# Hybrid block: modulated norm, rotary attention, gated linear recurrence, output projection

A Trainium2 kernel in Tile, and a series of changes to it. Each change is traced through the code, then its result is given.

The kernel normalises 1024 rows of `x`, transposes them into eight 128-feature chunks, and applies a scale and shift derived from `c` before the projections, the attention, the recurrence and the output product. In the opening part the transposes go through PSUM banks, `out_of` copies them into `xT`, and `hi_parts` and `lo_parts` write each chunk as a high and a low part for three-term products. The four groups in `starts` accumulate eight chunks each, while `modulate` and `scales_of` prepare the scale and shift of one chunk after another. `tc.manual_schedule` keeps TensorE, ScalarE, VectorE, GpSimd and SP in code order there, and the recorded reads and writes of each tile supply the waits between engines. At the end `finish` adds `x`, normalises by the root of the mean square, multiplies by `fg_bc` and stores, with the last 128 rows cut into three slices.

## The inputs

The reference program's inputs, by name, type and shape:

~~~text
x: float32 [1, 1024, 1024]
c: float32 [1, 1024]
positions: int32 [1, 1024]
w_ada: float32 [1, 1024, 3072]
b_ada: float32 [1, 3072]
norm_g: float32 [1, 1024]
w_in: float32 [1, 1024, 6656]
attn_sinks: float32 [1, 16]
conv_w: float32 [1, 4, 1024]
conv_b: float32 [1, 1024]
rg_wa: float32 [1, 4, 256, 256]
rg_ba: float32 [1, 1024]
rg_wx: float32 [1, 4, 256, 256]
rg_bx: float32 [1, 1024]
rg_lambda: float32 [1, 1024]
w_attn_proj: float32 [1, 1024, 1024]
w_rnn_proj: float32 [1, 1024, 1024]
w_out: float32 [1, 1024, 1024]
final_g: float32 [1024]
~~~

## The kernel

This version passes the check below. Parts that the changes do not touch are left out, as marked.

~~~python
import math
from contextlib import ExitStack, nullcontext
from itertools import chain
import numpy as np
import concourse.bass as bass
import concourse.tile as tile
from concourse import mybir
from concourse.masks import make_identity
from concourse._compat import with_exitstack
F32 = mybir.dt.float32
F32R = mybir.dt.float32r
U32 = mybir.dt.uint32
I32 = mybir.dt.int32
BF16 = mybir.dt.bfloat16
AF = mybir.ActivationFunctionType
ALU = mybir.AluOpType
AX = mybir.AxisListType
PSUM = bass.MemoryType.PSUM
P = 128
S = 1024
D = 1024
KC = 8
HALF = 512
NH = 16
NG = 4
EPS = 1e-6
ROT = 16
THETA = 500000.0
PK_C, PK_BSH, PK_BSC, PK_NG, PK_CW, PK_CB, PK_BA, PK_BX, PK_LAM = (
    0, 8, 16, 24, 32, 64, 72, 80, 88)
PK_N = 96
# ... lines 32 to 37 left out
SL = [slice(0, HALF), slice(HALF, S)]
XT = 12
DIAG = 0, 2, 4
KEEP_BUSY = 4
@with_exitstack
def tile_hybrid_block(ctx, tc, x, pk, rows, posr, posi, c_row, w_ss, w_gate, w_main, w_v,
                      w_g, w_ap, w_rp, w_out, out):
    nc = tc.nc
    V, A, G, T = nc.vector, nc.scalar, nc.gpsimd, nc.tensor
    def dma(dst, src, eng=nc.sync):
        dst, src = (a.bitcast(F32) if a.dtype == F32R else a for a in (dst, src))
        return eng.dma_start(dst, src)
    def f32(ap):
        return ap.bitcast(F32)
    def f32r(ap):
        return ap.bitcast(F32R)
    def pool(st, name, bufs=1, **kw):
        return st.enter_context(tc.tile_pool(name=name, bufs=bufs, reuse_waits="tile", **kw))
    const = ctx.enter_context(tc.tile_pool(name="const", bufs=1))
    w_ctx = ExitStack()
    wp = w_ctx.enter_context(tc.tile_pool(name="wp", bufs=1, side="right"))
    pb_ctx = ExitStack()
    pb = pb_ctx.enter_context(tc.tile_pool(name="pb", bufs=1, space=PSUM, side="right"))
    bk = [pb.tile([P, HALF], F32, name=f"bk{i}")[:] for i in range(4)]
    psm_ctx = ExitStack()
    psm = pool(psm_ctx, "psm", bufs=2, space=PSUM)
    pk_t = const.tile([P, PK_N], F32, name="pk_t")
    ident = const.tile([P, P], F32, name="ident")
    sp8 = const.tile([P, 8], F32, name="sp8")
    rbig = const.tile([P, S], BF16, name="rbig")
    def pcol(base, i):
        return pk_t[:, base + i:base + i + 1]
    def load_half(src):
        t = wp.tile([P, HALF], F32, tag="r", name="r", bufs=6)
        dma(t[:] if len(src.shape) == 2 else t[:].rearrange("p (a t) -> p a t", a=2), src)
        return t[:]
    def slot():
        return (wp.tile([P, HALF], F32R, tag="wh", name="wh", bufs=5),
                wp.tile([P, HALF], F32R, tag="wl", name="wl", bufs=5))
    def cast(dst, src, scale=1.0):
        if scale == 1.0:
            A.copy(dst[0][:], src)
        else:
            A.activation(dst[0][:], src, AF.Copy, scale=scale)
    def rest(dst, src, scale=1.0):
        if scale == 1.0:
            V.tensor_tensor(out=dst[1][:], in0=src, in1=f32(dst[0][:]), op=ALU.subtract)
        else:
            V.scalar_tensor_tensor(out=dst[1][:], in0=src, scalar=scale, in1=f32(dst[0][:]),
                                   op0=ALU.mult, op1=ALU.subtract)
    def split(dst, src, scale=1.0):
        cast(dst, src, scale)
        rest(dst, src, scale)
        return dst
    def load_w(src, scale=1.0):
        t = [load_half(src[:, SL[i]]) for i in range(2)]
        return [split(slot(), t[i], scale) for i in range(2)]
# ... lines 95 to 107 left out
    hba = ctx.enter_context(tc.tile_pool(name="hba", bufs=1))
    h_ctx = ExitStack()
    hb = h_ctx.enter_context(tc.tile_pool(name="hb", bufs=1))
    b12_ctx = ExitStack()
    b12 = b12_ctx.enter_context(tc.tile_pool(name="b12", bufs=1, side="right"))
    hh, hl, full = [], [], {}
    for kc in range(KC):
        for lst, nm in ((hh, "hh"), (hl, "hl")):
            if kc < 4:
                a = hba.tile([P, HALF], F32R, name=f"{nm}a{kc}")
                b = b12.tile([P, HALF], F32R, name=f"{nm}b{kc}")
                lst.append([a[:], b[:]])
            else:
                a = hb.tile([P, S], F32R, name=f"{nm}{kc}")
                lst.append([a[:, SL[0]], a[:, SL[1]]])
                full.setdefault(kc, []).append(a[:])
    xx = b12_ctx.enter_context(tc.tile_pool(name="xx", bufs=1, side="right"))
    hx = h_ctx.enter_context(tc.tile_pool(name="hx", bufs=4))
    xall = [hx.tile([P, 2, S], F32, tag="X", name="xT") for i in range(3)]
    xall.append(xx.tile([P, 2, S], F32, name="xT3"))
    xT = [xall[kc % 4][:, kc // 4, :] for kc in range(KC)]
    def mm_k(ps, w, kc, terms="hl", xh=hh, xl=hl):
        h, l = w[kc // 4]
        c0 = (kc % 4) * P
# ... lines 132 to 135 left out
        for ww, xx in prods:
            for hf in range(2):
                mm = T.matmul(ps[hf], ww, xx[kc][hf],
                              start=(kc == 0 and ww is w_h and xx is xh),
                              stop=(kc == KC - 1 and xx is xl))
        return mm
    def new_ps():
        t = psm.tile([P, 1024], F32, tag="main", name="pmain")
        return [t[:, SL[0]], t[:, SL[1]]]
    order = ExitStack()
    ET = mybir.EngineType
    order.enter_context(tc.manual_schedule(engines={ET.PE, ET.Activation, ET.DVE, ET.Pool,
                                                    ET.SP}))
    starts = [new_ps(), new_ps(), bk[2:], bk[:2]]
    N_ST = len(starts)
    START = (0, 1, 34, 35)
    with ExitStack() as st:
        sp = st.enter_context(tc.tile_pool(name="start", bufs=1, side="right"))
        c_row_t = [wp.tile([P, HALF], F32, tag="ws", name="c_row_t", bufs=3)[0:1, :]
                   for _ in range(2)]
        for i in range(2):
            dma(c_row_t[i], c_row[:, SL[i]], A)
        posr_t = sp.tile([P, 65], I32, name="posr_t")
        dma(posr_t[:], posr, G)
        invf_t = posr_t[:, 64:65].bitcast(F32)
        make_identity(nc, ident)
        xt, wada = [], {}
        for i in range(8):
            t = sp.tile([P, D], F32, tag="xt", name="xt", bufs=XT)
            dma(t[:], x[i * P:(i + 1) * P, :])
            xt.append(t)
        dma(pk_t[:], pk)
        def load_ss(kc):
            for a in (0, 1):
                wa_t = sp.tile([P, D], F32, tag="xt", name="wada", bufs=XT)
                dma(wa_t[:], w_ss[a * D + kc * P:a * D + (kc + 1) * P, :])
                wada[kc, a] = wa_t
        sw = [[None, None] for _ in starts]
        raw = {}
        def load_s(c, i):
            raw[c, i] = load_half(w_main[START[c]][:, SL[i]])
        def cast_s(c, i, eng=A):
            sw[c][i] = slot()
            if eng is G:
                G.tensor_copy(sw[c][i][0][:], raw[c, i])
            else:
                cast(sw[c][i], raw[c, i])
        def rest_s(c, i):
            rest(sw[c][i], raw[c, i])
        for c in (2, 3):
# ... lines 186 to 197 left out
        for kc in range(5, KC):
            load_ss(kc)
        rv = [load_half(w_v[i // 2][:, SL[i % 2]]) for i in range(4)]
        one_row = sp.tile([1, P], F32, name="one_row")
        warm = sp.tile([P, 1], F32, name="warm")
        V.memset(one_row[:], 1.0)
        zero = rbig[:, :HALF]
        V.memset(zero, 0.0)
        def turn_array(n):
            for i in range(n):
                T.matmul(bk[i % 2], zero[:, 0:P], zero, start=True, stop=True)
        V.memset(warm[:], 1.0)
        A.activation(warm[:], warm[:], AF.Sqrt)
        c_bc = sp.tile([P, D], F32, name="c_bc")
        psc = starts[0]
        turn_array(12)
        for hf in range(2):
            T.matmul(psc[hf], one_row[:], c_row_t[hf], start=True, stop=True)
        turn_array(2)
        mods = sp.tile([P, 16], F32, name="mods")
        gsc = sp.tile([P, 8], F32, name="gsc")
        shf = sp.tile([P, 8], F32, name="shf")
        bng = sp.tile([P, 8], F32, name="bng")
        def modulate(kc, which=(0, 1)):
            for a in which:
                jk = sp.tile([P, D], BF16, tag="junk2", name="jk")
                V.scalar_tensor_tensor(out=jk[:], in0=wada[kc, a][:], scalar=1.0, in1=c_bc[:],
                                       op0=ALU.mult, op1=ALU.mult,
                                       accum_out=mods[:, a * 8 + kc:a * 8 + kc + 1])
        def scales_of(kc):
            A.activation(shf[:, kc:kc + 1], mods[:, kc:kc + 1] if kc else bk[0][:, 0:1],
                         AF.Identity, bias=pcol(PK_BSH, kc))
            A.activation(gsc[:, kc:kc + 1], mods[:, 8 + kc:9 + kc], AF.Identity,
                         scale=pcol(PK_NG, kc), bias=bng[:, kc:kc + 1])
        def tiny(name, n=64):
            return sp.tile([P, n], F32, name=name)
        def rnd(name, src, unit, n=64):
            m = 1.5 * 2.0 ** 23 * unit
            t = tiny(name, n)
            G.tensor_scalar(out=t[:], in0=src, scalar1=m, scalar2=m, op0=ALU.add,
                            op1=ALU.subtract)
            return t
        def pair_of(name, a, b, op=ALU.subtract, n=64):
            t = tiny(name, n)
            G.tensor_tensor(out=t[:], in0=a, in1=b, op=op)
            return t
        trn = sp.tile([P, 2, 64], F32, name="trn")
        trf = trn[:].rearrange("p a t -> p (a t)")
        def angles():
            posf, ang = tiny("posf"), tiny("ang")
            G.tensor_copy(posf[:], posr_t[:, 0:64])
            yield 1
            G.tensor_scalar(out=ang[:], in0=posf[:], scalar1=invf_t, scalar2=None,
                            op0=ALU.mult)
            yield 1
            units = (2.0 ** 20, 2.0 ** 9, 2.0 ** -3)
            cons = [_split_const(u) for u in units]
            sums, tmp = [tiny(n) for n in ("sa", "sb", "sc_")], tiny("tmp")
            left = ang
            for i, unit in enumerate(units):
                piece = rnd(f"t{i}", left[:], unit)
                yield 1
                left = pair_of(f"a{i}", left[:], piece[:])
                yield 1
                for which, t in enumerate(sums):
                    k = float(cons[i][which] / unit)
                    o = t if i == 0 else tmp
                    G.tensor_scalar(out=o[:], in0=piece[:], scalar1=k, scalar2=None,
                                    op0=ALU.mult)
                    yield 1
                    if i:
                        G.tensor_tensor(out=t[:], in0=t[:], in1=tmp[:], op=ALU.add)
                        yield 1
            sa, sb, sc_ = sums
            ra = rnd("ra", sa[:], 1.0)
            yield 1
            fa = pair_of("fa", sa[:], ra[:])
            yield 1
            tt = pair_of("tt", fa[:], sb[:], ALU.add)
            yield 1
            rt = rnd("rt", tt[:], 1.0)
            yield 1
            ft = pair_of("ft", tt[:], rt[:])
            yield 1
            G.tensor_scalar(out=tmp[:], in0=left[:], scalar1=1.0 / (2.0 * math.pi),
                            scalar2=None, op0=ALU.mult)
            yield 1
            G.tensor_tensor(out=sc_[:], in0=sc_[:], in1=tmp[:], op=ALU.add)
            yield 1
            G.tensor_tensor(out=trn[:, 1, :], in0=ft[:], in1=sc_[:], op=ALU.add)
            yield 1
            G.tensor_scalar(out=trn[:, 0, :], in0=trn[:, 1, :], scalar1=0.25, scalar2=None,
                            op0=ALU.add)
            yield 1
            r2 = rnd("r2", trf, 1.0, 128)
            yield 1
            G.tensor_tensor(out=trf, in0=trf, in1=r2[:], op=ALU.subtract)
            yield 1
            G.tensor_scalar(out=trf, in0=trf, scalar1=2.0 * math.pi, scalar2=3.1415925,
                            op0=ALU.mult, op1=ALU.min)
            yield 1
            G.tensor_scalar(out=trf, in0=trf, scalar1=-3.1415925, scalar2=None, op0=ALU.max)
            yield 1
        ss = tiny("ss", 8)
        rr = tiny("rr", 8)
        junk_t = wp.tile([P, HALF], F32, tag="ws", name="junk", bufs=3)
        def square(i):
            A.activation(junk_t[:].bitcast(BF16), xt[i][:], AF.Square, accum_out=ss[:, i:i + 1])
        def mean(i):
            V.tensor_scalar(out=rr[:, i:i + 1], in0=ss[:, i:i + 1], scalar1=1.0 / D, scalar2=EPS,
                            op0=ALU.mult, op1=ALU.add)
        def root(i):
            A.activation(rr[:, i:i + 1], rr[:, i:i + 1], AF.Sqrt)
        def scaled(i):
# ... lines 312 to 316 left out
            else:
                dg[i] = sp.tile([P, P], F32, tag="dg", name="dg", bufs=2)
# ... lines 319 to 322 left out
        def flip(i):
            for kc in range(KC):
                c0 = kc // 4 * 256 + i % 2 * P
                o = banks[i // 2 % 2][kc % 4][:, c0:c0 + P]
                x_ = xt[i][:, kc * P:(kc + 1) * P]
                if i not in DIAG:
                    T.transpose(o, x_, ident[:])
                else:
                    T.matmul(o, x_, dg[i][:], start=True, stop=True)
        def out_of(j, p, eng):
            src = banks[j % 2][p].rearrange("p (a t) -> p a t", a=2)
            dst = xall[p][:, :, j * 256:(j + 1) * 256]
            if eng is A:
                A.copy(dst, src)
            else:
                V.tensor_copy(dst, src)
        def hi_parts(kc, between=lambda: None):
            kw = dict(scale=gsc[:, kc:kc + 1], bias=shf[:, kc:kc + 1])
            if kc < 4:
                for hf in range(2):
                    A.activation(hh[kc][hf], xT[kc][:, SL[hf]], AF.Identity, **kw)
            else:
                A.activation(full[kc][0], xT[kc], AF.Identity, **kw)
            between()
            A.activation(xT[kc], xT[kc], AF.Identity, **kw)
        angle = angles()
        def turn(n=100):
            for _ in range(n):
                if next(angle, 0) == 0:
                    break
# ... lines 353 to 375 left out
        for p in range(4):
            out_of(2, p, A)
        flip(7)
        for k in range(KC):
            T.matmul(bk[0][:, 0:1], wada[0, 0][:, k * P:(k + 1) * P], pcol(PK_C, k),
                     start=(k == 0), stop=(k == KC - 1))
        for i in range(KEEP_BUSY):
            T.matmul(bk[1], zero[:, 0:P], zero, start=True, stop=True)
        for c in (2, 3):
            cast_s(c, 0, G)
        cast_s(0, 0)
        turn()
        modulate(0, (1,))
        for p in range(2):
            out_of(3, p, A)
        scales_of(0)
        hi_parts(0, lambda: cast_s(1, 0))
        for c in (2, 3, 0):
            rest_s(c, 0)
        modulate(1)
        csn = sp.tile([P, 3, 64], F32, name="csn")
        def lo_parts(kc):
            if kc < 4:
                for hf in range(2):
                    V.tensor_tensor(out=hl[kc][hf], in0=xT[kc][:, SL[hf]],
                                    in1=f32(hh[kc][hf]), op=ALU.subtract)
            else:
                V.tensor_tensor(out=full[kc][1], in0=xT[kc], in1=f32(full[kc][0]),
                                op=ALU.subtract)
        def first(kc, terms, cs=range(N_ST)):
            for c in cs:
                h, l = sw[c][kc // 4]
                c0 = (kc % 4) * P
                for t_ in terms:
                    ww, xh = {"h": (h, hh), "w": (l, hh), "l": (h, hl)}[t_]
                    for hf in range(2):
                        T.matmul(starts[c][hf], ww[:, c0:c0 + P], xh[kc][hf],
                                 start=(kc == 0 and t_ == "h"), stop=(kc == KC - 1 and t_ == "l"))
        def chunks(kc, terms="hwl", cs=range(N_ST)):
            for c in cs:
                first(kc, terms, (c,))
        for t_ in "hw":
            first(0, t_, (2, 3, 0))
        scales_of(1)
        def more():
            out_of(3, 2, A)
            out_of(3, 3, A)
        hi_parts(1, more)
        rest_s(1, 0)
        for t_ in "hw":
            first(1, t_, (2, 3, 0))
        for t_ in "hw":
            for kc in range(2):
                first(kc, t_, (1,))
        lo_parts(0)
        modulate(2)
        scales_of(2)
        hi_parts(2)
        lo_parts(1)
        first(0, "l")
        first(1, "l")
        first(2, "h")
        modulate(3)
        scales_of(3)
        hi_parts(3)
        lo_parts(2)
        cast_s(0, 1)
        first(2, "wl")
        modulate(4)
        scales_of(4)
        hi_parts(4)
        lo_parts(3)
        rest_s(0, 1)
        chunks(3)
        A.activation(csn[:, 0:2, :].rearrange("p a t -> p (a t)"), trf, AF.Sin)
# ... lines 451 to 471 left out
    nh = [hn.tile([P, S], F32R, name=f"nh{i}") for i in range(KC)]
# ... lines 473 to 484 left out
    def make_operands(i):
        nl = hx.tile([P, 2, S], F32R, tag="X", name="nl")
# ... lines 487 to 494 left out
    W = {}
    rope_ctx = ExitStack()
    rpp = pool(rope_ctx, "rope")
    ctab = rpp.tile([P, S], F32, name="ctab")
    stab = rpp.tile([64, S], F32, name="stab")
    G.memset(ctab[64:128, :], 1.0)
    W["mgt"] = const.tile([P, P], U32, name="mgt")
    mf = rpp.tile([P, HALF], F32, tag="rh", name="mf", bufs=2)[:, :P]
# ... lines 503 to 510 left out
    def blk(w=HALF):
        return stp.tile([P, HALF], F32, tag="c", name="c", bufs=5)[:, :w]
    def to_k(r0, b, th):
        return [(k_d[r:r + P, 4 * th:4 * th + 4, b, :], P) for r in (r0, r0 + 2 * P)]
    def to_q(g):
        def of(r0, b, th):
            r = slice(r0 + 2 * P * b, r0 + 2 * P * b + P)
            return [(q_d[g][2 * th:2 * th + 2, r, :].rearrange("m p t -> p m t"), 256)]
# ... lines 519 to 532 left out
    def rope_b(src, th, dst, r0=P):
        t = {}
        def f1():
            t["h"] = rpp.tile([P, HALF], F32R, tag="rh", name="rhi", bufs=2)
            A.copy(t["h"][:], src())
        def f2():
            t["l"] = rpp.tile([P, HALF], F32R, tag="rl", name="rlo", bufs=2)
# ... lines 540 to 544 left out
    def now(*lists):
        for steps in zip(*lists):
            for st_ in steps:
                st_[3]()
    class Load:
        pe = act = dve = 0.0
    def put(st_):
        Load.act = max(Load.act, Load.pe) + st_[1]
        Load.dve = max(Load.dve, Load.pe) + st_[2]
        st_[3]()
# ... lines 555 to 570 left out
        def f():
            t.append(W["slot"])
            return W["slot"] >= t[0] + d
        return f
    def at_slot(t, *steps):
        for i, st_ in enumerate(steps):
            for one in st_ if isinstance(st_, list) else [st_]:
                fixed.setdefault(t + i, []).append(one)
    SLOT, GATE = 2.75, 5.5
    def product(ps, w, b, first=True):
        h, l = w
        for kc in range(4):
# ... lines 583 to 587 left out
    class Pair:
        def __init__(self, c, sinks, scale=1.0):
            self.c, self.sinks, self.scale = c, sinks, scale
        def place(self, s, par, last):
# ... lines 592 to 598 left out
            def tsum(dst, a, b, op):
                def f():
                    R[dst] = wp.tile([P, HALF], F32, tag="ws", name="ws", bufs=3)[:]
                    V.tensor_tensor(out=R[dst], in0=R[a], in1=R[b], op=op)
                return "D", 0, 0.69, f
            def hi(n):
                def f1():
                    O[n] = slot()
                    cast(O[n], R[n], sc)
                return "A", 0.62, 0, f1
            def lo(n):
                return "D", 0, 0.69, lambda: rest(O[n], R[n], sc)
            SUB, ADD = ALU.subtract, ALU.add
# ... lines 612 to 619 left out
            T_ = {}
            def keep(n, src):
                def f():
                    T_[n] = stp.tile([P, HALF], F32, tag=n, name=n)
                    A.copy(T_[n][:], src)
# ... lines 625 to 630 left out
                def f():
                    T_[n] = out_()
                    V.tensor_tensor(out=T_[n], in0=a(), in1=b(), op=SUB)
# ... lines 634 to 641 left out
                def add():
                    V.tensor_tensor(out=T_["u2"][:], in0=T_["u2"][:], in1=self.banks[3], op=ADD)
# ... lines 644 to 658 left out
    def flush():
        while behind:
            behind.pop(0)()
    def tanh_steps(dst, j, th, s):
        t = {}
        def f1():
            t["t"] = blk()
            A.activation(t["t"], s(), AF.Tanh, scale=0.5)
            store(dst[j][:, SL[th]], t["t"])
# ... lines 668 to 691 left out
    def place(pairs):
        for i, p in enumerate(pairs):
            p.place(7 * i, i % 2, i == len(pairs) - 1)
# ... lines 695 to 719 left out
    def open_rnn():
        rope_ctx.close()
        W["rn"] = pool(rn_ctx, "rnn")
    def xr_sinks(hb):
        xr = {}
        def row(ic):
            if "rn" not in W:
                open_rnn()
            if ic not in xr:
                xr[ic] = W["rn"].tile([P, S + 3], F32, tag="xa", name="xr", bufs=2)
                G.memset(xr[ic][:, 0:3], 0.0)
            return xr[ic]
        def copy(ic):
            return lambda s: [("A", 0.58, 0, lambda: A.copy(row(ic)[:, 3:3 + HALF], s()))]
        def half(ic):
            return lambda: row(ic)[:, 3 + HALF:3 + S]
        def conv(ic):
            def add(s):
                c, t = 2 * hb + ic, {}
                x_ = xr[ic]
                def base():
                    t["xc"] = W["rn"].tile([P, S], F32, tag="xc", name="xc", bufs=2)
# ... lines 742 to 747 left out
                def hi():
                    t["h"] = W["rn"].tile([P, S + 3], F32R, tag="xa", name="xch", bufs=2)
                    A.copy(t["h"][:, :S], t["xc"][:])
                def lo():
                    t["l"] = W["rn"].tile([P, S], F32R, tag="xcl", name="xcl", bufs=2)
# ... lines 753 to 755 left out
                taps = [("D", 0, 1.28, lambda k=k: tap(k)) for k in (2, 1, 0)]
                waiting[1].extend([[("A", 1.06, 0, base)], slots(1), *[[t_] for t_ in taps]])
                load0, split0 = gate_weights(hb, 0)
                if ic == 1:
                    waiting[1].append(load0)
                waiting[1].extend([slots(1), [("A", 1.06, 0, hi)], slots(1),
                                   [("D", 0, 1.22, lo)]])
                if ic == 1:
                    waiting[1].extend(split0 + [lambda: start_gates(hb)])
            return add
        def c12(s):
            return []
# ... lines 768 to 775 left out
        def f0():
            t["r"] = load_half(w_g[2 * hb + oc])
        def f1():
            t["w"] = slot()
            cast(t["w"], t["r"])
# ... lines 781 to 785 left out
    def ask(hb, oc):
        if ("g", (hb, oc)) not in W and (hb, oc) not in gq:
            gq.append((hb, oc))
        return ("g", (hb, oc)) in W
# ... lines 790 to 816 left out
        def free():
            one = Load.act if group[0][1] else Load.dve
            return not end or end[0] <= max(one, Load.pe) + 0.2
        def note(st_):
            def f():
                st_[3]()
                end[:] = [Load.act if st_[1] else Load.dve]
            return (*st_[:3], f)
        return [free, [note(st_) for st_ in group]]
    def extra():
# ... lines 827 to 831 left out
        for which in range(2):
            ps = psm.tile([P, 1024], F32, tag="main", name="pgate")
# ... lines 834 to 844 left out
    def after_gates(hb, oc):
        c, t = 2 * hb + oc, {}
        other = {"rz": "xcl", "it": "xcl", "th": "xa", "av": "xa"} if c == KC - 1 else {}
        def tl(n, tag=None, dt=F32):
            if n in other:
                w = S + 3 if other[n] == "xa" else S
                t[n] = W["rn"].tile([P, w], F32, tag=other[n], name=n, bufs=2)[:, :S]
            elif other:
                t[n] = t[tag] if dt == F32 else f32r(t[tag])
            else:
                t[n] = W["rn"].tile([P, S], dt, tag=tag or n, name=n)
            return t[n][:]
        def a1():
            A.activation(tl("rz"), W["g", (hb, oc)][0][:], AF.Sigmoid, bias=pcol(PK_BA, c))
        def a2():
            A.activation(tl("it"), W["g", (hb, oc)][1][:], AF.Sigmoid, bias=pcol(PK_BX, c))
        def d1():
            V.scalar_tensor_tensor(out=t["rz"][:], in0=t["rz"][:], scalar=sp8[:, c:c + 1],
                                   in1=rbig[:], op0=ALU.mult, op1=ALU.max)
        def d2():
            V.tensor_tensor(out=t["it"][:], in0=t["it"][:], in1=W["xc", hb, oc][2][:],
                            op=ALU.mult)
        def a3():
            A.activation(tl("th"), t["rz"][:], AF.Tanh)
        def a4():
            A.activation(tl("av"), t["rz"][:], AF.Exp, scale=-1.0)
        def a5():
            A.activation(t["rz"][:], t["av"][:], AF.Square)
        def d3():
            V.scalar_tensor_tensor(out=t["th"][:], in0=t["rz"][:], scalar=1.0, in1=t["th"][:],
                                   op0=ALU.add, op1=ALU.mult)
        def a6():
            A.activation(t["th"][:], t["th"][:], AF.Sqrt, scale=2.0 ** 20)
# ... lines 878 to 881 left out
        def d5():
            V.tensor_tensor_scan(out=t["rz"][:], data0=t["av"][:], data1=t["it"][:],
                                 initial=0.0, op0=ALU.mult, op1=ALU.add)
        def d6():
            V.tensor_tensor(out=t["rz"][:], in0=t["rz"][:], in1=t["gg"][:], op=ALU.mult)
        def a7():
            A.copy(tl("yh", "av", F32R), t["rz"][:])
            dma(yh_d[c], t["yh"][:], G if c == KC - 1 else nc.sync)
# ... lines 890 to 898 left out
    def decay():
        gm = pool(rope_ctx, "gm", side="right")
        t = {}
        def load():
            t["pos"] = gm.tile([P, S], I32, name="pos")
            dma(t["pos"][:], posi.to_broadcast([P, S]), G)
        def reset():
            V.tensor_scalar(out=rbig[:], in0=t["pos"][:], scalar1=0.0, scalar2=200.0,
                            op0=ALU.is_equal, op1=ALU.mult)
        def tiny(n):
            t[n] = gm.tile([P, 8], F32, name=n)
            return t[n][:]
        lam = pk_t[:, PK_LAM:PK_LAM + 8]
        def lam_a():
            A.activation(tiny("lam_u"), lam, AF.Abs)
            A.activation(t["lam_u"][:], t["lam_u"][:], AF.Exp, scale=-1.0)
# ... lines 915 to 935 left out
    def v_prep(g):
        t = {}
        vpp = W["vpp"]
        def f0():
            t["v"] = vpp.tile([P, 8, 64], F32, tag="v32", name="v32")
            dma(t["v"][:], v_d[:, :, g, :], G)
        def f1():
            t["d"] = vpp.tile([P, 8, 64], F32, tag="d32", name="d32")
# ... lines 944 to 946 left out
        def f2():
            for n_ in ("vs", "dv"):
                t[n_] = vpp.tile([P, 8, P], F32R, tag=n_, name=n_)
# ... lines 950 to 961 left out
    U = {}
    def open_attn():
# ... lines 964 to 971 left out
        W["sink"] = W["pp"].tile([P, NH], F32, name="sink", bufs=1)
# ... lines 973 to 975 left out
    def load_kq(m):
        g, t0 = m // 4, (m % 4) * 256
        ks = W["kq"].tile([P, 3, 2, P], F32R, tag="ks", name="ks")
# ... lines 979 to 982 left out
        qs = W["kq"].tile([P, 4, 256], F32R, tag="qs", name="qs")
        dma(qs[:], q_d[g][m % 4].rearrange("(a j) t -> a j t", j=4))
        U["kq", m] = ks, qs
    def load_v(m):
        g, n0 = m // 4, (m % 4) * 2
        vd = at.tile([P, 2, 2, P], F32R, tag="vd", name="vd", bufs=2)
# ... lines 989 to 994 left out
    def sink(u):
        px = U["p", u] = W["pp"].tile([P, 4, P + 1], F32, tag="p", name="p")
        gs = slice(u // 8 * 4, u // 8 * 4 + 4)
        G.tensor_copy(px[:, :, P:P + 1], W["sink"][:, gs].unsqueeze(2))
    def scores(u):
# ... lines 1000 to 1003 left out
        s_full = psx.tile([P, 1024], F32, tag="s", name="s_ps")
# ... lines 1005 to 1010 left out
        sm = W["pp"].tile([P, 2, 4], F32, tag="small", name="small", bufs=4)
# ... lines 1012 to 1014 left out
    def maxima_a(u):
        s_ps, px, sm = U["s", u]
        A.copy(px[:, :, 0:P], s_ps[:, :, P:])
# ... lines 1018 to 1038 left out
    def transposed(u):
        px = U.pop(("s", u))[1]
        pt = psx.tile([P, 4, P], F32, tag="t", name="pt")
# ... lines 1042 to 1044 left out
    def split_a(u):
        phc = at.tile([P, 4, P], F32R, tag="phc", name="phc")
        A.copy(phc[:], U["t", u][0][:])
        U["t", u].append(phc)
    def split_d(u):
        pt, phc = U.pop(("t", u))
        plc = at.tile([P, 4, P], F32R, tag="plc", name="plc")
        V.tensor_tensor(out=plc[:], in0=pt[:], in1=f32(phc[:]), op=ALU.subtract)
        U["m", u] = phc, plc
    def masks(u):
        phc, plc = U["m", u]
        ms = []
        if u % 8:
            for s_, tag in ((phc, "phm"), (plc, "plm")):
                d_ = W["yo"].tile([P, 4, P], F32R, tag=tag, name=tag)
# ... lines 1060 to 1064 left out
    def values(u):
# ... lines 1066 to 1070 left out
        pv = psx.tile([P, 4 * P], F32, tag="v", name="pv")
# ... lines 1072 to 1077 left out
    def join_a(u):
        pvv = U["pv", u][0]
        ob = W["yo"].tile([P, 2, P], F32, tag="ob", name="ob")
# ... lines 1081 to 1083 left out
    def join_d(u):
        g, n = u // 8, u % 8
        pvv, ob = U.pop(("pv", u))
        if n % 2 == 0:
            W["yq"] = W["yo"].tile([P, 2, 256], F32, tag="yq", name="yq", bufs=3)
# ... lines 1089 to 1094 left out
    def load_r(e):
        src = w_rp[e] if e < KC else w_ap[e - KC]
        R[e] = [load_half(src[:, SL[i]]) for i in range(2)]
    later_a, later_d = [], []
    def prep_r(e, i):
        def f1():
            O[e, i] = slot()
            cast(O[e, i], R[e][i])
# ... lines 1103 to 1106 left out
    def do_later():
        for todo in (later_a, later_d):
            while todo:
                todo.pop(0)()
    def load_y(c):
# ... lines 1112 to 1118 left out
        h_ = W["yp"].tile([P, S], F32R, tag="Y", name="yh")
        l_ = W["yp"].tile([P, S], F32R, tag="Y", name="yl")
# ... lines 1121 to 1124 left out
    def rp_steps():
# ... lines 1126 to 1128 left out
        rp_acc.extend(psr.tile([P, S], F32, name=f"rp{i}") for i in range(2))
# ... lines 1130 to 1136 left out
        def finish(c):
            def f():
                flush()
                t = W["tout"].tile([P, S], F32, tag="rp", name="rp32")
# ... lines 1141 to 1165 left out
    AH, AL = [], []
    def a_alloc():
        for g in range(NG):
            for lst, nm in ((AH, "ah"), (AL, "al")):
                if lst is AL and g == 3:
                    t = [W["hpool"].tile([P, HALF], F32R, name="al6", bufs=1)]
                    t += [wp.tile([P, HALF], F32R, tag="ws", name="al7", bufs=3)
                          for i in range(3)]
                    lst.append([[t[2 * a + i][:] for i in range(2)] for a in range(2)])
                else:
                    t = W["hpool"].tile([P, 2, S], F32R, tag="H", name=nm)
                    lst.append([[t[:, a, t_] for t_ in SL] for a in range(2)])
                    U[nm, g] = t
    def load_gq(m):
        g, t0 = m // 4, (m % 4) * 256
        t = load_half(ga_d[g][m % 4])
        U["gq", m] = t.rearrange("p (a t) -> p a t", a=2)
# ... lines 1183 to 1185 left out
        def f1():
            gq = U.pop(("gq", m))
            V.tensor_tensor(out=y[:], in0=y[:], in1=gq, op=ALU.mult)
# ... lines 1189 to 1202 left out
    C_GA, C_XR, C_GR, C_MA, C_MR = 10, 18, 26, 34, 42
    MA = [Pair(C_MA + 2 * g, tanh_sinks(sma_d[2 * g:2 * g + 2], False)) for g in range(NG)]
    MR = [Pair(C_MR + 2 * g, tanh_sinks(smr_d[2 * g:2 * g + 2], False, g == NG - 1))
          for g in range(NG)]
    GA = [Pair(C_GA + 2 * g, tanh_sinks(ga_d[g], True)) for g in range(NG)]
    GR = [Pair(C_GR + 2 * g, tanh_sinks(sgr_d[2 * g:2 * g + 2], True)) for g in range(NG)]
    XR = [Pair(C_XR + 2 * h, xr_sinks(h)) for h in range(4)]
    Q = [Pair(2 + 2 * g, rope_q(g), 0.125) for g in range(NG)]
    pairs = [Q[0], Q[1], MA[1], Q[2], Q[3], XR[0], GR[0], GR[1], XR[1], MA[2], GR[2], MR[0],
             XR[2], MR[1], MA[3], GA[0], XR[3], GR[3], MR[2]] + GA[1:] + MR[3:]
    N_ATT = 1
# ... lines 1214 to 1224 left out
    def v_store(th):
        for i in range(2):
            vv = wp.tile([P, HALF], F32, tag="ws", name="vv", bufs=3)
# ... lines 1228 to 1230 left out
    def begin(*slots_):
        for t in slots_:
            for st_ in fixed.pop(t, ()):
                put(st_)
    place(pairs)
    def part(i, steps):
        return [steps(hf)(lambda: starts[i][hf]) for hf in range(2)]
    def half(r, scale=1.0):
        t = slot()
        cast(t, r, scale)
# ... lines 1241 to 1310 left out
    KEEP = 2
    left = 7 * len(pairs) - W["slot"] + 32
    def piece():
        nonlocal left
        left -= 1
        next(more)
# ... lines 1317 to 1381 left out
    def new_ps():
        turn[0] += 1
        return rp_acc[turn[0] // 2 % 2] if turn[0] % 2 else psy.tile(
            [P, 1024], F32, tag="main", name="pmain")
    tpool = pool(ctx, "tpool", bufs=2)
    gate_bc = tpool.tile([P, D], F32, name="gate_bc", bufs=1)
# ... lines 1388 to 1390 left out
    def load_wg(i):
        t = tpool.tile([P, 2, D], F32, tag="T", name="wg", bufs=2)
        dma(t[:], w_gate.rearrange("(k a p) n -> k p a n", a=2, p=P)[i])
        wg.append(t)
    def gate_step(i):
        for a in range(2):
            w, c = wg[i][:, a, :], pcol(PK_C, 2 * i + a)
            if i + a == 0:
                V.tensor_scalar(out=gate_bc[:], in0=w, scalar1=c, scalar2=None, op0=ALU.mult)
            else:
                V.scalar_tensor_tensor(out=gate_bc[:], in0=w, scalar=c, in1=gate_bc[:],
                                       op0=ALU.mult, op1=ALU.add)
        if i < 2:
            load_wg(i + 2)
        elif i == 3:
            b = tpool.tile([P, 2, D], F32, tag="T", name="bg", bufs=2)
            dma(b[:, 0, :], rows[0:1, 0:D].to_broadcast([P, D]))
            wg.append(b)
    def gate_sum():
        ps = new_ps()
        t = tpool.tile([P, 2, D], F32R, tag="T", name="gs", bufs=2)
        o = wp.tile([P, HALF], F32R, tag="wh", name="ones_r", bufs=5)
        A.copy(o[:, 0:P], ones)
        A.copy(t[:, 0, :], gate_bc[:])
        V.tensor_tensor(out=t[:, 1, :], in0=gate_bc[:], in1=f32(t[:, 0, :]), op=ALU.subtract)
        for i in range(2):
            for hf in SL:
                T.matmul(ps[:, hf], o[:, 0:P], t[:, i, hf], start=(i == 0), stop=(i == 1))
        V.tensor_tensor(out=gate_bc[:], in0=ps[:], in1=wg[4][:, 0, :], op=ALU.add)
    load_wg(0)
    load_wg(1)
    ahh, alh = [[lst[c // 2][c % 2] for c in range(KC)] for lst in (AH, AL)]
    mh = [None] * KC
    ml = [None] * KC
    wo = [None] * KC
    def load_wo(k, pool, tag):
        w32 = tpool.tile([P, D], F32, tag="tt", name="wo32", bufs=2)
        dma(w32[:], w_out[k * P:(k + 1) * P, :])
        V.scalar_tensor_tensor(out=w32[:], in0=w32[:], scalar=0.25, in1=gate_bc[:],
                               op0=ALU.mult, op1=ALU.mult)
        t = pool.tile([P, 2, D], F32R, tag=tag, name="wo")
        h_, l_ = t[:, 0, :], t[:, 1, :]
        A.copy(h_, w32[:])
        V.tensor_tensor(out=l_, in0=w32[:], in1=f32(h_), op=ALU.subtract)
        wo[k] = (h_, l_)
    def ap_k(ps, c, kcs):
        for kc in kcs:
            mm_k([ps[:, t] for t in SL], (O[KC + c, 0], O.get((KC + c, 1))), kc, xh=ahh, xl=alh)
# ... lines 1439 to 1444 left out
    for c in range(KC):
# ... lines 1446 to 1454 left out
        s_ = tpool.tile([P, S], F32, tag="ss", name="sma", bufs=2)
        dma(s_[:], sma_d[c])
        t = tpool.tile([P, S], F32, tag="tt", name="tt", bufs=2)
        dma(t[:], tr_d[c])
        r_ = tpool.tile([P, S], F32, tag="sr", name="smr", bufs=1)
# ... lines 1460 to 1467 left out
        else:
            mh[c], ml[c] = [
                [m[:, SL[0]], m[:, SL[1]]] for m in
                [ypool.tile([P, S], F32R, tag="Y", name=n_) for n_ in ("mh", "ml")]]
# ... lines 1472 to 1485 left out
    fg_bc = tail1.tile([P, D], F32, name="fg_bc")
# ... lines 1487 to 1490 left out
    cuts = [slice(0, 512), slice(512, 768), slice(768, 1024)]
    def out_k(ps, t, k, sls=halves):
        th, ts_ = t // 4, slice(t % 4 * P, (t % 4 + 1) * P)
        h_, l_ = wo[k]
        for lhs, w in ((mh, h_), (mh, l_), (ml, h_)):
            for sl in sls:
                T.matmul(ps[:, sl], lhs[k][th][:, ts_], w[:, sl],
                         start=(k == 0 and w is h_ and lhs is mh),
                         stop=(k == KC - 1 and lhs is ml))
    xos = []
    def load_x(t):
        xo = tail.tile([P, D], F32, tag="xo", name="xo", bufs=4)
        dma(xo[:], x[t * P:(t + 1) * P, :])
        xos.append(xo)
    def finish(pss, t, sls):
        xo = xos[t]
        o = tail.tile([P, D], F32, tag="o", name="o", bufs=3)
        fs = tail.tile([P, 6], F32, tag="fst", name="fst")
        for i, (ps, sl) in enumerate(zip(pss, sls)):
            V.tensor_tensor(out=xo[:, sl], in0=xo[:, sl], in1=ps[:, sl], op=ALU.add)
            A.activation(o[:, sl], xo[:, sl], AF.Square, accum_out=fs[:, i:i + 1])
            if len(sls) > 1:
                if i == 0:
                    xg = tail.tile([P, HALF], F32, tag="xg", name="xg", bufs=1)
                    G.tensor_tensor(out=xo[:, sl], in0=xo[:, sl], in1=fg_bc[:, sl], op=ALU.mult)
                else:
                    V.tensor_tensor(out=xg[:, sl.start - HALF:sl.stop - HALF], in0=xo[:, sl],
                                    in1=fg_bc[:, sl], op=ALU.mult)
            if i and i < len(sls) - 1:
                V.tensor_tensor(out=fs[:, 0:1], in0=fs[:, 0:1], in1=fs[:, i:i + 1], op=ALU.add)
            if i == max(len(sls) - 2, 0):
                V.tensor_scalar(out=fs[:, 4:5], in0=fs[:, 0:1], scalar1=1.0 / D, scalar2=EPS,
                                op0=ALU.mult, op1=ALU.add)
        if len(sls) == 1:
            A.activation(fs[:, 4:5], fs[:, 4:5], AF.Sqrt)
            V.reciprocal(fs[:, 5:6], fs[:, 4:5])
            V.scalar_tensor_tensor(out=o[:], in0=xo[:], scalar=fs[:, 5:6], in1=fg_bc[:],
                                   op0=ALU.mult, op1=ALU.mult)
            dma(out[t * P:(t + 1) * P, :], o[:])
        else:
            lo, hi = slice(0, HALF), slice(HALF, D)
            n = len(sls) - 1
            A.activation(fs[:, 4:5], fs[:, n:n + 1], AF.Sqrt, scale=1.0 / D, bias=fs[:, 4:5])
            V.reciprocal(fs[:, 5:6], fs[:, 4:5])
            A.activation(o[:, lo], xo[:, lo], AF.Copy, scale=fs[:, 5:6])
            V.tensor_scalar(out=o[:, hi], in0=xg[:], scalar1=fs[:, 5:6], scalar2=None,
                            op0=ALU.mult)
            dma(out[t * P:(t + 1) * P, hi], o[:, hi])
            dma(out[t * P:(t + 1) * P, lo], o[:, lo], A)
    for t in range(3):
        load_x(t)
    first = [new_ps() for _ in range(3)]
    for lo, hi in ((0, 2), (2, 4), (4, 8)):
        for t in range(3):
            for k in range(lo, hi):
                out_k(first[t], t, k)
    for t in range(3):
        finish([first[t]], t, [slice(0, D)])
    for t in range(3, 8):
        load_x(t)
        if t < 7:
            ps = new_ps()
            for k in range(KC):
                out_k(ps, t, k)
            finish([ps], t, [slice(0, D)])
        else:
            pss = [new_ps() for _ in cuts]
            for ps, sl in zip(pss, cuts):
                for k in range(KC):
                    out_k(ps, t, k, (sl,))
            finish(pss, t, cuts)
def _main_cols():
    cols = []
    r1 = list(range(0, 32))
    r2 = list(range(32, 64))
    def quad(base):
        for rr in (r1, r2):
            cols.extend(base + 64 * j + d for d in rr for j in range(4))
    quad(1024)
    for g in range(4):
        quad(256 * g)
    cols.extend(range(1536, 1536 + 5 * 1024))
    return np.array(cols)
def _chunks(w):
    k, n = w.shape
    return np.ascontiguousarray(
        w.reshape(k // 128, 128, n // 128, 128).transpose(2, 1, 0, 3).reshape(n // 128, 128, k))
def _pc(v):
    return np.asarray(v).reshape(-1, 128).T
def arrange(inputs):
    i = {k: np.asarray(v) for k, v in inputs.items()}
    w_in = i["w_in"][0]
    w_ada = i["w_ada"][0]
    b_ada = i["b_ada"][0]
    cw = i["conv_w"][0]
    a = {}
    a["x"] = np.ascontiguousarray(i["x"][0])
    a["pk"] = np.ascontiguousarray(np.concatenate(
        [_pc(i["c"][0]), _pc(b_ada[:1024]), _pc(b_ada[1024:2048]), _pc(i["norm_g"][0])]
        + [_pc(cw[k]) for k in range(4)]
        + [_pc(i["conv_b"][0]), _pc(i["rg_ba"][0]), _pc(i["rg_bx"][0]), _pc(i["rg_lambda"][0])],
        axis=1))
    a["rows"] = np.concatenate([b_ada[2048:], i["final_g"], i["attn_sinks"][0]])[None, :]
    pos = i["positions"][0]
    f = (np.float32(THETA) ** (-np.arange(0, ROT, 2, dtype=np.float32) / np.float32(ROT)))
    a["posr"] = np.ascontiguousarray(np.concatenate(
        [np.broadcast_to(pos.reshape(1, 16, 64), (8, 16, 64)).reshape(128, 64).astype(np.int32),
         np.repeat(f.astype(np.float32), 16)[:, None].copy().view(np.int32)], axis=1))
    a["posi"] = np.ascontiguousarray(pos[None, :])
    a["c_row"] = np.ascontiguousarray(i["c"])
    a["w_ss"] = np.ascontiguousarray(w_ada[:, :2048].T)
    a["w_ss"][:128] = w_ada[:, :128].reshape(8, 128, 128).transpose(1, 0, 2).reshape(128, 1024)
    a["w_gate"] = np.ascontiguousarray(w_ada[:, 2048:])
    a["w_main"] = _chunks(w_in[:, _main_cols()])
    a["w_v"] = np.ascontiguousarray(
        w_in[:, 1280:1536].reshape(2, 4, 128, 256).transpose(0, 2, 1, 3).reshape(2, 128, 1024))
    wg = np.stack([i["rg_wa"][0], i["rg_wx"][0]], axis=1)
    a["w_g"] = np.ascontiguousarray(
        wg.reshape(4, 2, 2, 128, 2, 128).transpose(0, 4, 3, 1, 2, 5).reshape(8, 128, 512))
    a["w_ap"] = _chunks(i["w_attn_proj"][0])
    a["w_rp"] = _chunks(i["w_rnn_proj"][0])
    a["w_out"] = np.ascontiguousarray(i["w_out"][0])
    return a
def kernel(**inputs):
# ... lines 1615 to 1618 left out
    args = [nc.dram_tensor(n, a.shape, mybir.dt.from_np(a.dtype), kind="ExternalInput").ap()
            for n, a in arrays.items()]
    o = nc.dram_tensor("out", (S, D), F32, kind="ExternalOutput").ap()
# ... lines 1622 to 1626 left out
~~~

## The check

Each version is built for the chip and then run in the instruction-level simulator with its race detector on. The run must end, and the outputs must be finite and agree with the reference within bounds. A version can fail by a data race (a PSUM bank conflict among them), a semaphore race, a deadlock, NaN or inf, wrong values, a read of memory that it has not written, or a refusal by the build. The simulator fills memory that was never written with NaN and refuses most reads of bytes that still belong to an earlier tile. Tile gives a tile its slot at its first write; tiles of one tag take their slots in the order in which the code first writes them, while other ready work may be reordered; a deadlock over slots is found when the kernel is built.

## Change 1, to the kernel above

~~~diff
--- before.py
+++ after.py
@@ -38,9 +38,9 @@
 SL = [slice(0, HALF), slice(HALF, S)]
 XT = 12
 DIAG = 0, 2, 4
-KEEP_BUSY = 4
+KEEP_BUSY = 8
 @with_exitstack
-def tile_hybrid_block(ctx, tc, x, pk, rows, posr, posi, c_row, w_ss, w_gate, w_main, w_v,
+def tile_hybrid_block(ctx, tc, x, pk, rows, posr, posi, invf, c_row, w_ss, w_gate, w_main, w_v,
                       w_g, w_ap, w_rp, w_out, out):
     nc = tc.nc
     V, A, G, T = nc.vector, nc.scalar, nc.gpsimd, nc.tensor
@@ -155,9 +155,10 @@
                    for _ in range(2)]
         for i in range(2):
             dma(c_row_t[i], c_row[:, SL[i]], A)
-        posr_t = sp.tile([P, 65], I32, name="posr_t")
+        posr_t = sp.tile([P, 64], I32, name="posr_t")
         dma(posr_t[:], posr, G)
-        invf_t = posr_t[:, 64:65].bitcast(F32)
+        invf_t = sp.tile([P, 1], F32, name="invf_t")
+        dma(invf_t[:], invf, G)
         make_identity(nc, ident)
         xt, wada = [], {}
         for i in range(8):
@@ -210,23 +211,23 @@
         A.activation(warm[:], warm[:], AF.Sqrt)
         c_bc = sp.tile([P, D], F32, name="c_bc")
         psc = starts[0]
-        turn_array(12)
+        turn_array(8)
         for hf in range(2):
             T.matmul(psc[hf], one_row[:], c_row_t[hf], start=True, stop=True)
-        turn_array(2)
+        turn_array(6)
         mods = sp.tile([P, 16], F32, name="mods")
         gsc = sp.tile([P, 8], F32, name="gsc")
         shf = sp.tile([P, 8], F32, name="shf")
         bng = sp.tile([P, 8], F32, name="bng")
-        def modulate(kc, which=(0, 1)):
-            for a in which:
+        def modulate(kc):
+            for a in (0, 1):
                 jk = sp.tile([P, D], BF16, tag="junk2", name="jk")
                 V.scalar_tensor_tensor(out=jk[:], in0=wada[kc, a][:], scalar=1.0, in1=c_bc[:],
                                        op0=ALU.mult, op1=ALU.mult,
                                        accum_out=mods[:, a * 8 + kc:a * 8 + kc + 1])
         def scales_of(kc):
-            A.activation(shf[:, kc:kc + 1], mods[:, kc:kc + 1] if kc else bk[0][:, 0:1],
-                         AF.Identity, bias=pcol(PK_BSH, kc))
+            A.activation(shf[:, kc:kc + 1], mods[:, kc:kc + 1], AF.Identity,
+                         bias=pcol(PK_BSH, kc))
             A.activation(gsc[:, kc:kc + 1], mods[:, 8 + kc:9 + kc], AF.Identity,
                          scale=pcol(PK_NG, kc), bias=bng[:, kc:kc + 1])
         def tiny(name, n=64):
@@ -245,9 +246,9 @@
         trf = trn[:].rearrange("p a t -> p (a t)")
         def angles():
             posf, ang = tiny("posf"), tiny("ang")
-            G.tensor_copy(posf[:], posr_t[:, 0:64])
+            G.tensor_copy(posf[:], posr_t[:])
             yield 1
-            G.tensor_scalar(out=ang[:], in0=posf[:], scalar1=invf_t, scalar2=None,
+            G.tensor_scalar(out=ang[:], in0=posf[:], scalar1=invf_t[:, 0:1], scalar2=None,
                             op0=ALU.mult)
             yield 1
             units = (2.0 ** 20, 2.0 ** 9, 2.0 ** -3)
@@ -376,20 +377,20 @@
         for p in range(4):
             out_of(2, p, A)
         flip(7)
-        for k in range(KC):
-            T.matmul(bk[0][:, 0:1], wada[0, 0][:, k * P:(k + 1) * P], pcol(PK_C, k),
-                     start=(k == 0), stop=(k == KC - 1))
-        for i in range(KEEP_BUSY):
-            T.matmul(bk[1], zero[:, 0:P], zero, start=True, stop=True)
+        turn_array(KEEP_BUSY)
         for c in (2, 3):
             cast_s(c, 0, G)
         cast_s(0, 0)
         turn()
-        modulate(0, (1,))
+        modulate(0)
         for p in range(2):
             out_of(3, p, A)
         scales_of(0)
-        hi_parts(0, lambda: cast_s(1, 0))
+        def more():
+            out_of(3, 2, A)
+            out_of(3, 3, A)
+            cast_s(1, 0)
+        hi_parts(0, more)
         for c in (2, 3, 0):
             rest_s(c, 0)
         modulate(1)
@@ -414,20 +415,16 @@
         def chunks(kc, terms="hwl", cs=range(N_ST)):
             for c in cs:
                 first(kc, terms, (c,))
-        for t_ in "hw":
-            first(0, t_, (2, 3, 0))
+        rest_s(1, 0)
+        first(0, "h", (2, 3, 0))
+        first(0, "w", (2, 3, 0))
+        first(0, "h", (1,))
         scales_of(1)
-        def more():
-            out_of(3, 2, A)
-            out_of(3, 3, A)
-        hi_parts(1, more)
-        rest_s(1, 0)
-        for t_ in "hw":
-            first(1, t_, (2, 3, 0))
-        for t_ in "hw":
-            for kc in range(2):
-                first(kc, t_, (1,))
+        hi_parts(1)
+        first(1, "h")
+        first(0, "w", (1,))
         lo_parts(0)
+        first(1, "w")
         modulate(2)
         scales_of(2)
         hi_parts(2)
@@ -1408,14 +1405,8 @@
             wg.append(b)
     def gate_sum():
         ps = new_ps()
-        t = tpool.tile([P, 2, D], F32R, tag="T", name="gs", bufs=2)
-        o = wp.tile([P, HALF], F32R, tag="wh", name="ones_r", bufs=5)
-        A.copy(o[:, 0:P], ones)
-        A.copy(t[:, 0, :], gate_bc[:])
-        V.tensor_tensor(out=t[:, 1, :], in0=gate_bc[:], in1=f32(t[:, 0, :]), op=ALU.subtract)
-        for i in range(2):
-            for hf in SL:
-                T.matmul(ps[:, hf], o[:, 0:P], t[:, i, hf], start=(i == 0), stop=(i == 1))
+        for hf in SL:
+            T.matmul(ps[:, hf], ones, gate_bc[:, hf], start=True, stop=True)
         V.tensor_tensor(out=gate_bc[:], in0=ps[:], in1=wg[4][:, 0, :], op=ALU.add)
     load_wg(0)
     load_wg(1)
@@ -1540,7 +1531,7 @@
     for t in range(3):
         load_x(t)
     first = [new_ps() for _ in range(3)]
-    for lo, hi in ((0, 2), (2, 4), (4, 8)):
+    for lo, hi in ((0, 4), (4, 8)):
         for t in range(3):
             for k in range(lo, hi):
                 out_k(first[t], t, k)
@@ -1592,14 +1583,13 @@
         axis=1))
     a["rows"] = np.concatenate([b_ada[2048:], i["final_g"], i["attn_sinks"][0]])[None, :]
     pos = i["positions"][0]
+    a["posr"] = np.ascontiguousarray(
+        np.broadcast_to(pos.reshape(1, 16, 64), (8, 16, 64)).reshape(128, 64))
+    a["posi"] = np.ascontiguousarray(pos[None, :])
     f = (np.float32(THETA) ** (-np.arange(0, ROT, 2, dtype=np.float32) / np.float32(ROT)))
-    a["posr"] = np.ascontiguousarray(np.concatenate(
-        [np.broadcast_to(pos.reshape(1, 16, 64), (8, 16, 64)).reshape(128, 64).astype(np.int32),
-         np.repeat(f.astype(np.float32), 16)[:, None].copy().view(np.int32)], axis=1))
-    a["posi"] = np.ascontiguousarray(pos[None, :])
+    a["invf"] = np.repeat(f.astype(np.float32), 16)[:, None].copy()
     a["c_row"] = np.ascontiguousarray(i["c"])
     a["w_ss"] = np.ascontiguousarray(w_ada[:, :2048].T)
-    a["w_ss"][:128] = w_ada[:, :128].reshape(8, 128, 128).transpose(1, 0, 2).reshape(128, 1024)
     a["w_gate"] = np.ascontiguousarray(w_ada[:, 2048:])
     a["w_main"] = _chunks(w_in[:, _main_cols()])
     a["w_v"] = np.ascontiguousarray(
~~~

The change passes `invf` as its own input, computes chunk 0's shift through `modulate` from an unpermuted `w_ss`, reorders the first products, makes `gate_sum` one fp32 product and regroups warm-up and output matmuls. Two things are to be checked: whether `mods[:, 0:1]` holds chunk 0's shift when `scales_of(0)` reads it, and whether `out_of(3, 2, A)` and `out_of(3, 3, A)` read their banks before `first` overwrites them.

`arrange` no longer permutes the first 128 rows, so row p of `w_ss` is column p of `w_ada`, and `load_ss(0)` puts it on partition p of `wada[0, 0]`. `modulate(0)` multiplies that row by `c_bc` and sums 1024 products into `mods[:, a * 8 + kc:a * 8 + kc + 1]`, which is column 0 for `a` = 0. `scales_of(0)` stands after it and reads `mods[:, kc:kc + 1]`, so the ScalarE read waits for the VectorE write and receives the shift.

`more` runs both copies inside `hi_parts(0, more)`, ahead of every `first` call in the code. A matmul into a bank that an earlier copy reads is held behind that copy. `first(0, "h", (1,))` opens `starts[1]` with `start` true before the other chunk 0 and chunk 1 terms add to it.

`invf` stands between `posi` and `c_row` in the signature and in `arrange` alike. In `gate_sum` each half of `ps` gets one product with `start=True, stop=True`.

Verdict: it passes the check.

Result: the version passed the check.

## Change 2, on top of change 1

~~~diff
--- before.py
+++ after.py
@@ -1500,32 +1500,22 @@
         for i, (ps, sl) in enumerate(zip(pss, sls)):
             V.tensor_tensor(out=xo[:, sl], in0=xo[:, sl], in1=ps[:, sl], op=ALU.add)
             A.activation(o[:, sl], xo[:, sl], AF.Square, accum_out=fs[:, i:i + 1])
-            if len(sls) > 1:
-                if i == 0:
-                    xg = tail.tile([P, HALF], F32, tag="xg", name="xg", bufs=1)
-                    G.tensor_tensor(out=xo[:, sl], in0=xo[:, sl], in1=fg_bc[:, sl], op=ALU.mult)
-                else:
-                    V.tensor_tensor(out=xg[:, sl.start - HALF:sl.stop - HALF], in0=xo[:, sl],
-                                    in1=fg_bc[:, sl], op=ALU.mult)
-            if i and i < len(sls) - 1:
-                V.tensor_tensor(out=fs[:, 0:1], in0=fs[:, 0:1], in1=fs[:, i:i + 1], op=ALU.add)
-            if i == max(len(sls) - 2, 0):
-                V.tensor_scalar(out=fs[:, 4:5], in0=fs[:, 0:1], scalar1=1.0 / D, scalar2=EPS,
-                                op0=ALU.mult, op1=ALU.add)
+        for i in range(1, len(sls)):
+            V.tensor_tensor(out=fs[:, 0:1], in0=fs[:, 0:1], in1=fs[:, i:i + 1], op=ALU.add)
+        V.tensor_scalar(out=fs[:, 4:5], in0=fs[:, 0:1], scalar1=1.0 / D, scalar2=EPS,
+                        op0=ALU.mult, op1=ALU.add)
+        A.activation(fs[:, 4:5], fs[:, 4:5], AF.Sqrt)
+        V.reciprocal(fs[:, 5:6], fs[:, 4:5])
         if len(sls) == 1:
-            A.activation(fs[:, 4:5], fs[:, 4:5], AF.Sqrt)
-            V.reciprocal(fs[:, 5:6], fs[:, 4:5])
             V.scalar_tensor_tensor(out=o[:], in0=xo[:], scalar=fs[:, 5:6], in1=fg_bc[:],
                                    op0=ALU.mult, op1=ALU.mult)
             dma(out[t * P:(t + 1) * P, :], o[:])
         else:
             lo, hi = slice(0, HALF), slice(HALF, D)
-            n = len(sls) - 1
-            A.activation(fs[:, 4:5], fs[:, n:n + 1], AF.Sqrt, scale=1.0 / D, bias=fs[:, 4:5])
-            V.reciprocal(fs[:, 5:6], fs[:, 4:5])
+            G.tensor_tensor(out=xo[:, lo], in0=xo[:, lo], in1=fg_bc[:, lo], op=ALU.mult)
             A.activation(o[:, lo], xo[:, lo], AF.Copy, scale=fs[:, 5:6])
-            V.tensor_scalar(out=o[:, hi], in0=xg[:], scalar1=fs[:, 5:6], scalar2=None,
-                            op0=ALU.mult)
+            V.scalar_tensor_tensor(out=o[:, hi], in0=xo[:, hi], scalar=fs[:, 5:6],
+                                   in1=fg_bc[:, hi], op0=ALU.mult, op1=ALU.mult)
             dma(out[t * P:(t + 1) * P, hi], o[:, hi])
             dma(out[t * P:(t + 1) * P, lo], o[:, lo], A)
     for t in range(3):
~~~

The change makes `finish` sum all squares after its slice loop, share one square root and reciprocal between both branches, and apply `fg_bc` to the sliced tile at the end without `xg`. Two things are to be checked: whether each half of `xo` is multiplied by `fg_bc` exactly once and only after its Square, and whether `fs[:, 4:5]` and `fs[:, 5:6]` are written from the full sum before use.

`cuts` covers columns 0 to 511, 512 to 767 and 768 to 1023. The slice loop now only adds `ps` into `xo[:, sl]` and squares the result into `o[:, sl]`, with the sum of the squares going to `fs`. After it, `G.tensor_tensor(out=xo[:, lo], ...)` multiplies the lower half by `fg_bc` once, and the upper half meets `fg_bc` once, inside `V.scalar_tensor_tensor(out=o[:, hi], ...)`. The GpSimd write follows the Square of columns 0 to 511 in the code, so it waits for that read, and the Copy of `xo[:, lo]` waits for the write.

Each Square writes `fs[:, i:i + 1]`. With three slices these are columns 0, 1 and 2, and `range(1, 3)` adds columns 1 and 2 into column 0. With one slice `range(1, 1)` is empty and column 0 is already the full sum. `V.tensor_scalar` then writes column 4 from column 0, Sqrt replaces it, and `V.reciprocal` writes column 5, all ahead of the branch. Every read of column 5 therefore follows its write.

Verdict: it passes the check.

Result: the version passed the check.

## Change 3, to the kernel above

~~~diff
--- before.py
+++ after.py
@@ -389,7 +389,11 @@
         for p in range(2):
             out_of(3, p, A)
         scales_of(0)
-        hi_parts(0, lambda: cast_s(1, 0))
+        def more():
+            out_of(3, 2, A)
+            out_of(3, 3, A)
+            cast_s(1, 0)
+        hi_parts(0, more)
         for c in (2, 3, 0):
             rest_s(c, 0)
         modulate(1)
@@ -414,20 +418,16 @@
         def chunks(kc, terms="hwl", cs=range(N_ST)):
             for c in cs:
                 first(kc, terms, (c,))
-        for t_ in "hw":
-            first(0, t_, (2, 3, 0))
+        rest_s(1, 0)
+        first(0, "h", (2, 3, 0))
+        first(0, "w", (2, 3, 0))
+        first(0, "h", (1,))
         scales_of(1)
-        def more():
-            out_of(3, 2, A)
-            out_of(3, 3, A)
-        hi_parts(1, more)
-        rest_s(1, 0)
-        for t_ in "hw":
-            first(1, t_, (2, 3, 0))
-        for t_ in "hw":
-            for kc in range(2):
-                first(kc, t_, (1,))
+        hi_parts(1)
+        first(1, "h")
+        first(0, "w", (1,))
         lo_parts(0)
+        first(1, "w")
         modulate(2)
         scales_of(2)
         hi_parts(2)
~~~

The change moves the last two `out_of(3, ...)` copies into `hi_parts(0, more)`, moves `rest_s(1, 0)` earlier, and interleaves the `starts[1]` products of chunks 0 and 1 with the others. Two things are to be checked: whether the banks of `starts[1]` are copied out before `first(0, "h", (1,))` writes them, and whether the fixed engine orders leave every `sw` and `hh` operand produced before its matmul without a circular wait.

`more` calls `out_of(3, 2, A)` and `out_of(3, 3, A)` between the `hh[0]` activations and the last activation of `hi_parts(0, more)`. `first(0, "h", (1,))` comes later in the code, so its write to a bank that those copies read is held behind them. Of the transposed data `hi_parts(0)` itself needs only `xall[0]`, completed by `out_of(3, 0, A)` above.

ScalarE runs the two copies, `cast_s(1, 0)`, the `xT[0]` update, `scales_of(1)` and then `hh[1]`. VectorE runs `rest_s` for groups 2, 3 and 0, `modulate(1)`, `rest_s(1, 0)` and `lo_parts(0)`. Both parts of `sw[1][0]` thus precede `first(0, "h", (1,))`, and `hi_parts(1)` precedes `first(1, "h")`. The four pairs of index 0 fit the five slots of "wh" and of "wl".

Each of these waits points to an earlier line of one code order, which every engine follows, so no circle closes. `starts[1]` opens with `start` true at chunk 0 and only accumulates afterwards.

Verdict: it passes the check.

Result: the version passed the check.

## Change 4, on top of change 3

~~~diff
--- before.py
+++ after.py
@@ -376,16 +376,12 @@
         for p in range(4):
             out_of(2, p, A)
         flip(7)
-        for k in range(KC):
-            T.matmul(bk[0][:, 0:1], wada[0, 0][:, k * P:(k + 1) * P], pcol(PK_C, k),
-                     start=(k == 0), stop=(k == KC - 1))
-        for i in range(KEEP_BUSY):
-            T.matmul(bk[1], zero[:, 0:P], zero, start=True, stop=True)
+        turn_array(KEEP_BUSY)
         for c in (2, 3):
             cast_s(c, 0, G)
         cast_s(0, 0)
         turn()
-        modulate(0, (1,))
+        modulate(0)
         for p in range(2):
             out_of(3, p, A)
         scales_of(0)
~~~

The change replaces the `wada[0, 0]` column matmuls and the `bk[1]` fillers with `turn_array(KEEP_BUSY)`, and lets `modulate(0)` compute both of its columns. Two things are to be checked: whether `bk[0][:, 0:1]` holds chunk 0's shift when `scales_of(0)` reads it, and whether `modulate(0)` reads `wada[0, 0]` in the layout that `arrange` gives the first 128 rows of `w_ss`.

`scales_of(0)` takes its shift input from `mods[:, kc:kc + 1] if kc else bk[0][:, 0:1]`, a line that the diff leaves alone. `KEEP_BUSY` is 4, so `turn_array` writes `bk[0]` at `i` = 0 and 2 with `start=True`, multiplying `zero` by `zero`, and `zero` was set by `V.memset(zero, 0.0)`. The lines from there to `scales_of(0)` do casts, angles, `modulate(0)` and copies out of banks, and none writes `bk[0]`. Column 0 of `bk[0]` is 0, so `shf[:, 0:1]` becomes the bias `pcol(PK_BSH, 0)` alone.

`arrange` still stores `w_ada[128k + p, j]` at row p, column 128k + j of the first 128 rows. `modulate(0)` multiplies that element by `c[128k + j]` and sums over j as well, which is no shift. It lands in `mods[:, 0:1]`, which `scales_of(0)` does not read.

`hi_parts(0)` applies `shf[:, 0:1]` as bias to `hh[0]` and `xT[0]`. All 128 features of chunk 0 lose the part of their shift that depends on `c`, the products of `hh` and `hl` use them, and finite but wrong outputs result.

Verdict: it gives wrong values.

Result: the version gave wrong values.

~~~text
output 0 (1, 1024, 1024): relative error 3.938e-02 (under 2e-2 is asked for); farthest at (0, 816, 493): -43.69841003417969 for -72.99868774414062
~~~

## Change 5, to the kernel above

~~~diff
--- before.py
+++ after.py
@@ -376,16 +376,12 @@
         for p in range(4):
             out_of(2, p, A)
         flip(7)
-        for k in range(KC):
-            T.matmul(bk[0][:, 0:1], wada[0, 0][:, k * P:(k + 1) * P], pcol(PK_C, k),
-                     start=(k == 0), stop=(k == KC - 1))
-        for i in range(KEEP_BUSY):
-            T.matmul(bk[1], zero[:, 0:P], zero, start=True, stop=True)
+        turn_array(KEEP_BUSY)
         for c in (2, 3):
             cast_s(c, 0, G)
         cast_s(0, 0)
         turn()
-        modulate(0, (1,))
+        modulate(0)
         for p in range(2):
             out_of(3, p, A)
         scales_of(0)
~~~

The change puts `turn_array(KEEP_BUSY)` in place of the `wada[0, 0]` column matmuls and the separate `bk[1]` fillers, and calls `modulate(0)` for both columns. Two things are to be checked: whether the first 128 rows of `w_ss` are laid out as `modulate(0)` expects for `mods[:, 0:1]`, and whether the source that `scales_of(0)` reads for `shf[:, 0:1]` holds chunk 0's shift.

The first 128 rows of `w_ss` are rewritten by `w_ada[:, :128].reshape(8, 128, 128).transpose(1, 0, 2)`. Row p therefore holds input rows p, 128 + p and so on, each with 128 output columns, an arrangement made for a matmul that contracts over partitions. `modulate(0)` contracts along the row instead, against `c_bc`, so it pairs `w_ada[128k + p, j]` with `c[128k + j]`. The sum in `mods[:, 0:1]` is not the shift of feature p.

For `kc` = 0 `scales_of` does not use that column in any case: the expression `if kc else bk[0][:, 0:1]` picks the bank. The eight matmuls that put the product of weights and `c` there are removed. `turn_array(KEEP_BUSY)` runs four matmuls of `zero` by `zero`, two of them into `bk[0]` with `start=True`, and no line up to `scales_of(0)` writes that bank again. The read returns 0.

`shf[:, 0:1]` is left with `pcol(PK_BSH, 0)` only. `hi_parts(0)` adds this bias to all of chunk 0, so 128 features enter the products of `hh` and `hl` with a wrong shift and the output departs from the reference.

Verdict: it gives wrong values.

Result: the version gave wrong values.

~~~text
output 0 (1, 1024, 1024): relative error 3.938e-02 (under 2e-2 is asked for); farthest at (0, 816, 493): -43.69841003417969 for -72.99617004394531
~~~

## Change 6, on top of change 3

~~~diff
--- before.py
+++ after.py
@@ -1529,12 +1529,10 @@
             dma(out[t * P:(t + 1) * P, :], o[:])
         else:
             lo, hi = slice(0, HALF), slice(HALF, D)
-            n = len(sls) - 1
-            A.activation(fs[:, 4:5], fs[:, n:n + 1], AF.Sqrt, scale=1.0 / D, bias=fs[:, 4:5])
-            V.reciprocal(fs[:, 5:6], fs[:, 4:5])
+            G.tensor_tensor(out=xo[:, lo], in0=xo[:, lo], in1=fg_bc[:, lo], op=ALU.mult)
             A.activation(o[:, lo], xo[:, lo], AF.Copy, scale=fs[:, 5:6])
-            V.tensor_scalar(out=o[:, hi], in0=xg[:], scalar1=fs[:, 5:6], scalar2=None,
-                            op0=ALU.mult)
+            V.scalar_tensor_tensor(out=o[:, hi], in0=xo[:, hi], scalar=fs[:, 5:6],
+                                   in1=fg_bc[:, hi], op0=ALU.mult, op1=ALU.mult)
             dma(out[t * P:(t + 1) * P, hi], o[:, hi])
             dma(out[t * P:(t + 1) * P, lo], o[:, lo], A)
     for t in range(3):
~~~

The change edits the multi-slice branch of `finish`: it removes the Sqrt activation and the reciprocal, adds a GpSimd product of `xo[:, lo]` with `fg_bc`, and forms the upper half from `xo` instead of `xg`. Two things are to be checked: whether `xo[:, lo]` is multiplied by `fg_bc` exactly once, and whether `fs[:, 5:6]` is written with the reciprocal root before that branch reads it.

For the last block `finish` runs with `cuts`, and at `i` = 0 the loop executes `G.tensor_tensor(out=xo[:, sl], in0=xo[:, sl], in1=fg_bc[:, sl], op=ALU.mult)` on columns 0 to 511. The added line does the same to `xo[:, lo]`, which is those 512 columns, so the lower half carries `fg_bc` twice. That is a fault of value, visible only when finished outputs are compared.

`fs` is a [P, 6] tile. With three slices the Squares write columns 0, 1 and 2, the running sum rewrites column 0, and `V.tensor_scalar` writes column 4 at `i` = 1. The only remaining `V.reciprocal(fs[:, 5:6], fs[:, 4:5])` sits under `if len(sls) == 1`, so this tile's column 5 has no writer.

`A.activation(o[:, lo], ...)` and `V.scalar_tensor_tensor(out=o[:, hi], ...)` both read it. The slots of tag "fst" pass through eight `finish` calls; the line that sets their number is left out, but with fewer than eight slots those bytes still belong to an earlier block's tile. The simulator then refuses the read before any output is compared; a chip would scale by whatever lies there, such as another block's reciprocal root.

Verdict: it reads memory that it has not written, or goes out of bounds.

Result: the version read memory that it had not written, or went out of bounds.

~~~text
RuntimeError: Attempt to read data for sbuf tensor fst_8675 (id: 1522) accessed memory that's potentially conflicting with
  - fst_8531 (line 1508, id: 1516)
~~~
